# A change to a kernel

A Trainium2 kernel in Tile. Each change is traced through the code before it is run; then its result is given, and at the end why.

## The inputs

From the reference program:

~~~python
D_MODEL = 1024
BATCH = 1
SEQ = 1024
DEPTH = 1
CHUNK = 64
CONV_WIDTH = D_MODEL
CONV_GROUPS = 16
CONV_K = 3
LRU_WIDTH = D_MODEL
LRU_HEADS = 16
LRU_HEAD_DIM = LRU_WIDTH // LRU_HEADS
LRU_CONV_K = 4
LRU_C = 8.0
D_FF = ((-(-8 * D_MODEL // 3)) + 255) // 256 * 256
RMS_EPS = 1e-6
IN_WIDTHS = (CONV_WIDTH, CONV_WIDTH, CONV_WIDTH, LRU_WIDTH, LRU_WIDTH, D_MODEL, D_MODEL)
IN_TOTAL = sum(IN_WIDTHS)
SPLIT_POINTS = tuple(int(v) for v in np.cumsum(IN_WIDTHS)[:-1])
kernel_name = "hybrid_shortconv_rglru_gated_merge"
_drawn_inputs = setup_inputs
def setup_inputs(seed: int = 0) -> dict:
    key = jax.random.key(seed)
    ks = jax.random.split(key, 24)
    f32 = jnp.float32
    nrm = lambda k, shape, fan_in: jax.random.normal(k, shape, f32) * (fan_in ** -0.5)
    x = jax.random.normal(ks[0], (BATCH, SEQ, D_MODEL), f32)
    ln1_g = 1.0 + 0.02 * jax.random.normal(ks[1], (DEPTH, D_MODEL), f32)
    w_in = nrm(ks[2], (DEPTH, D_MODEL, IN_TOTAL), D_MODEL)
    conv_a_w = nrm(ks[3], (DEPTH, CONV_K, CONV_WIDTH), CONV_K)
    conv_b_w = nrm(ks[4], (DEPTH, LRU_CONV_K, LRU_WIDTH), LRU_CONV_K)
    conv_b_b = 0.02 * jax.random.normal(ks[5], (DEPTH, LRU_WIDTH), f32)
    lru_wa = nrm(ks[6], (DEPTH, LRU_HEADS, LRU_HEAD_DIM, LRU_HEAD_DIM), LRU_HEAD_DIM)
    lru_ba = 0.02 * jax.random.normal(ks[7], (DEPTH, LRU_WIDTH), f32)
    lru_wx = nrm(ks[8], (DEPTH, LRU_HEADS, LRU_HEAD_DIM, LRU_HEAD_DIM), LRU_HEAD_DIM)
    lru_bx = 0.02 * jax.random.normal(ks[9], (DEPTH, LRU_WIDTH), f32)
    u = jax.random.uniform(ks[10], (DEPTH, LRU_WIDTH), f32, 0.9, 0.999)
    s = u ** (1.0 / LRU_C)
    lru_lambda = jnp.log(s) - jnp.log1p(-s)
    w_out_a = nrm(ks[11], (DEPTH, CONV_WIDTH, D_MODEL), CONV_WIDTH)
    w_out_b = nrm(ks[12], (DEPTH, LRU_WIDTH, D_MODEL), LRU_WIDTH)
    gate_bias = 0.02 * jax.random.normal(ks[13], (DEPTH, 2, D_MODEL), f32)
    w_o = nrm(ks[14], (DEPTH, D_MODEL, D_MODEL), D_MODEL)
    ln2_g = 1.0 + 0.02 * jax.random.normal(ks[15], (DEPTH, D_MODEL), f32)
    w_ffn_gate = nrm(ks[16], (DEPTH, D_MODEL, D_FF), D_MODEL)
    w_ffn_up = nrm(ks[17], (DEPTH, D_MODEL, D_FF), D_MODEL)
    w_ffn_down = nrm(ks[18], (DEPTH, D_FF, D_MODEL), D_FF)
    final_g = 1.0 + 0.02 * jax.random.normal(ks[19], (D_MODEL,), f32)
    return {"x": x, "ln1_g": ln1_g, "w_in": w_in, "conv_a_w": conv_a_w,
            "conv_b_w": conv_b_w, "conv_b_b": conv_b_b, "lru_wa": lru_wa,
            "lru_ba": lru_ba, "lru_wx": lru_wx, "lru_bx": lru_bx,
            "lru_lambda": lru_lambda, "w_out_a": w_out_a, "w_out_b": w_out_b,
            "gate_bias": gate_bias, "w_o": w_o, "ln2_g": ln2_g,
            "w_ffn_gate": w_ffn_gate, "w_ffn_up": w_ffn_up,
            "w_ffn_down": w_ffn_down, "final_g": final_g}
def setup_inputs(seed=0):
    import zlib
    import numpy as np
    out = dict(_drawn_inputs(seed))
    spreads = {}
    factors = {'ln1_g': 2.743,
     'lru_ba': 59.662,
     'lru_bx': 54.703,
     'gate_bias': 8.0,
     'ln2_g': 12.072,
     'final_g': 8.047,
     'conv_b_b': 4.791}
    for name, (base, spread) in spreads.items():
        noise = np.random.default_rng([zlib.crc32(name.encode()), seed]).standard_normal(out[name].shape)
        drawn = base * np.exp(spread * noise) if base else spread * noise
        out[name] = __import__('jax').numpy.asarray(drawn.astype(out[name].dtype))
    for name, factor in factors.items():
        out[name] = (out[name] * factor).astype(out[name].dtype)
    return out
~~~

## The kernel

This version passes the check below.

~~~python
from collections import deque
from contextlib import ExitStack
import concourse.bass as bass
import concourse.tile as tile
from concourse import mybir
from concourse._compat import with_exitstack
from concourse.masks import make_identity
F32 = mybir.dt.float32
F32R = mybir.dt.float32r
AF = mybir.ActivationFunctionType
ALU = mybir.AluOpType
P = 128
T = 1024
D = 1024
KT = D // P
HN = 512
H0, H1 = slice(0, HN), slice(HN, T)
NFF = 22
EPS = 1e-6
NF, NW, NRAW, NSUM, NS, NT = 28, 6, 6, 3, 5, 10
LEAD = 5
PRIO = 400
GROUPS = ((0, 3), (3, 3), (6, 3))
LAST = 18
PIECES = ((0, 512), (512, 256), (768, 256))
V_CA, V_CB, V_CBB, V_BA, V_BX, V_LAM = 0, 24, 56, 64, 72, 80
V_GA, V_GB, V_G1, V_G2, V_GF = 88, 96, 104, 112, 120
NV = 128
PRODS = {
    "P1": ("A11", "B11", "a", True),
    "P5": ("S1", "T1", "c", True),
    "P6": ("S2", "T2", "b", False),
    "P2": ("A12", "B21", "a", False),
    "P7": ("S3", "T3", "b", False),
    "P4": ("A22", "T4", "b", False),
    "P3": ("S4", "B22", "c", False),
}
FORMS = ("B11", "T1", "T2", "B21", "T3", "T4", "B22")
@with_exitstack
def trunk(ctx: ExitStack, tc: tile.TileContext, xT, w_first, w_std, w_more, w_in, w_ob, w_oa, w_o, w_gu, wd0, wd1, wd2, w_dl,
          lru, vec, out):
    nc = tc.nc
    cp = ctx.enter_context(tc.tile_pool(name="cp", bufs=1))
    sb = ctx.enter_context(tc.tile_pool(name="sb", bufs=1))
    dr = ctx.enter_context(tc.tile_pool(name="dr", bufs=1, space=bass.MemoryType.DRAM))
    pp = ctx.enter_context(tc.tile_pool(name="pp", bufs=2, space=bass.MemoryType.PSUM))
    cnt = [0]
    def nm(s):
        cnt[0] += 1
        return f"{s}{cnt[0]}"
    def form(s):
        return sb.tile([P, 2, HN], F32R, tag="f", name=nm(s), bufs=NF)
    def wide(s, dt=F32):
        return sb.tile([P, T], dt, tag="f", name=nm(s), bufs=NF)
    def wtile(s):
        return sb.tile([P, 2, HN], F32R, tag="w", name=nm(s), bufs=NW)
    def raw_t(s):
        return sb.tile([P, HN], F32, tag="raw", name=nm(s), bufs=NRAW)
    def sum_t(s, dt=F32):
        return sb.tile([P, HN], dt, tag="sum", name=nm(s), bufs=NSUM)
    pool = {"s": tc.tile_pool(name="lp", bufs=1)}
    pool["now"] = pool["s"].__enter__()
    def second_pool():
        tick(1000)
        pool["s"].__exit__(None, None, None)
        pool["now"] = ctx.enter_context(tc.tile_pool(name="vp", bufs=1))
        pool["late"] = True
    def half(s, dt=F32):
        if "late" in pool:
            return sum_t(s, dt)
        return pool["now"].tile([P, HN], dt, tag="s", name=nm(s), bufs=NS)
    def late_t(s):
        return pool["now"].tile([P, T], F32, tag="v", name=nm(s), bufs=2)
    def tt(s):
        return sb.tile([P, T], F32, tag="t", name=nm(s), bufs=NT)
    def bank(tag):
        return pp.tile([P, HN], F32, tag=tag, name=nm("ps" + tag), bufs=2)
    sc = cp.tile([P, NV], F32, name="sc")
    nc.gpsimd.dma_start(sc, vec)
    ones_r = cp.tile([P, P], F32R, name="ones_r")
    nc.vector.memset(ones_r.bitcast(F32), 1.0)
    epst = cp.tile([P, 1], F32, name="epst")
    nc.vector.memset(epst, EPS)
    def col(base, c):
        return sc[:, base + c : base + c + 1]
    def split(src, hi, lo):
        nc.scalar.activation(hi, src, AF.Copy)
        nc.vector.tensor_sub(lo, src, hi.bitcast(F32))
    def split_w(src, s, n=HN):
        w = wtile(s)
        split(src, w[:, 0, :n], w[:, 1, :n])
        return w
    def mm(o, l, r, start, stop):
        nc.tensor.matmul(o, lhsT=l, rhs=r, start=start, stop=stop, skip_group_check=True)
    def sum_split(S, banks, tile_of):
        for h, b in zip((H0, H1), banks):
            hi, lo = tile_of("shi"), tile_of("slo")
            split(S[:, h], hi, lo)
            for i, s in enumerate((lo, hi)):
                mm(b, ones_r, s, i == 0, i == 1)
    def rstd(pst, R, v, y):
        n = pst.shape[-1]
        if n > 256:
            nc.scalar.activation(y, pst, AF.Ln, scale=1.0 / D, bias=epst[:, 0:1])
            nc.scalar.activation(y, y, AF.Exp, scale=-0.5)
        else:
            nc.scalar.activation(y, pst, AF.Sqrt, scale=1.0 / D, bias=epst[:, 0:1])
        nc.vector.tensor_scalar(v, pst, 1.0 / D, EPS, op0=ALU.mult, op1=ALU.add)
        if n <= 256:
            nc.vector.reciprocal(y, y)
        nc.vector.tensor_mul(v, v, y)
        nc.vector.scalar_tensor_tensor(v, v, -0.5, y, op0=ALU.mult, op1=ALU.mult)
        nc.vector.scalar_tensor_tensor(R, v, 1.5, y, op0=ALU.add, op1=ALU.mult)
    def form_steps(y, F, qs):
        def keep(n, q, src):
            f = form(n.lower())
            split(src, f[:, 0, :], f[:, 1, :])
            F[n][q] = f
        def b11(q):
            a, b = y[2 * q], y[2 * q + 1]
            keep("B11", q, a[:, H0])
            nc.vector.tensor_sub(a[:, H0], a[:, H0], a[:, H1])
        def b21(q):
            a, b = y[2 * q], y[2 * q + 1]
            keep("B21", q, b[:, H0])
            nc.vector.tensor_sub(b[:, H0], b[:, H0], a[:, H0])
        def t2(q):
            a, b = y[2 * q], y[2 * q + 1]
            nc.vector.tensor_add(a[:, H0], b[:, H1], a[:, H0])
            keep("T2", q, a[:, H0])
        def t1(q):
            keep("T1", q, y[2 * q][:, H0])
        def t3(q):
            a, b = y[2 * q], y[2 * q + 1]
            nc.vector.tensor_sub(a[:, H1], a[:, H1], b[:, H1])
            keep("T3", q, a[:, H1])
        def t4(q):
            keep("T4", q, y[2 * q + 1][:, H0])
        def b22(q):
            keep("B22", q, y[2 * q + 1][:, H1])
        return [[lambda q=q, f=f: f(q) for q in qs] for f in (b11, t1, t2, b21, t3, t4, b22)]
    seq = []
    class Pair:
        def __init__(self, w, F, nk, ev, c11=None):
            self.w, self.F, self.nk, self.ev, self.c11 = w, F, nk, ev, c11
            self.wf = {}
            self.raw = None
            self.classic = self.lone = False
            self.banks = {}
            self.before, self.after = {}, {}
    def add_stage(pairs, late=False):
        for i, p in enumerate(pairs):
            plist.append(p)
            full = [(p, x, 0, p.nk) for x in ("P1", "P5", "P6", "P2", "P7")]
            prev = add_stage.prev
            end = [] if prev is None else [(prev, x, 0, prev.nk) for x in ("P4", "P3")]
            if late and i < 2:
                p.classic, p.lone = True, i == 0
                part = [(p, x, 0, p.nk - 1) for x in ("P1", "P5", "P6")]
                if i == 0:
                    seq.extend(part[:2] + end[:1] + part[2:] + end[1:])
                else:
                    seq.extend(part)
                    for o in pairs[:2]:
                        seq.extend((o, x, o.nk - 1, o.nk) for x in ("P1", "P5", "P6"))
                    a, b = ([(o, x, 0, o.nk) for x in ("P2", "P7")] for o in pairs[:2])
                    seq.extend(a + b[:1] + end + b[1:])
            elif end:
                seq.extend(full[:2] + end[:1] + full[2:3] + end[1:] + full[3:])
            else:
                seq.extend(full)
            add_stage.prev = p
    add_stage.prev = None
    plist = []
    def end_stages():
        seq.extend((add_stage.prev, x, 0, add_stage.prev.nk) for x in ("P4", "P3"))
    def load_w(p):
        if p.raw is not None:
            return
        p.raw, p.sums = {}, {}
        order = ("A11", "A21", "A22", "A12") if p.lone else ("A11", "A22", "A21", "A12")
        for n in order:
            i = ("A11", "A12", "A21", "A22").index(n)
            p.raw[n] = raw_t("raw")
            nc.sync.dma_start(p.raw[n][:, : p.nk * P], p.w[:, i].rearrange("p k m -> p (k m)"))
    def left_form(p, x):
        n = PRODS[x][0]
        if n in p.wf:
            return
        c = p.nk * P
        load_w(p)
        if n == "A11" and p is not plist[-1]:
            load_w(plist[plist.index(p) + 1])
        r, s = p.raw, p.sums
        def add(t, a, b, n=n):
            nc.vector.tensor_add(t[:, :c], a[:, :c], b[:, :c])
            s[n] = t
        if n == "S1":
            add(sum_t("s"), r["A21"], r["A22"])
        if n == "S2":
            add(s["S1"], s["S1"], r["A11"])
        if n == "S4":
            add(s["S2"], s["S2"], r["A12"])
        if n == ("S2" if p.lone else "S3"):
            add(sum_t("s"), r["A11"], r["A21"], "S3")
        p.wf[n] = split_w((s[n] if n in s else r[n])[:, :c], "w" + n.lower(), c)
    bg = deque()
    def tick(n=1):
        for _ in range(n):
            if bg:
                bg.popleft()()
    def product(p, x, k0, k1):
        wn, bn, tag, opens = PRODS[x]
        if tag not in p.banks:
            p.banks[tag] = bank(tag)
        b, w = p.banks[tag], p.wf[wn]
        for k in range(k0, k1):
            f = p.F[bn][k]
            for n, (i, j) in enumerate(((1, 0), (0, 1), (0, 0))):
                mm(b, w[:, i, k * P : (k + 1) * P], f[:, j, :],
                   (opens or p.classic and x == "P6") and k == 0 and n == 0, k == p.nk - 1 and n == 2)
    def read_banks(p, x):
        b = p.banks
        if x == "P1":
            p.t = tt("ca"), tt("cb")
            if p.classic:
                nc.scalar.activation(p.t[1][:, H0], b["a"], AF.Copy)
            else:
                b["b"] = bank("b")
                nc.scalar.activation(b["b"], b["a"], AF.Copy, scale=-1.0)
        t0, t1 = p.t
        if x == "P5" and not p.classic:
            nc.scalar.activation(t1[:, H1], b["c"], AF.Copy)
        if x == "P6":
            if p.classic:
                nc.vector.tensor_sub(t0[:, H1], b["b"], t1[:, H0])
            else:
                nc.scalar.activation(t0[:, H1], b["b"], AF.Copy)
        if x == "P2":
            if p.c11:
                p.c11(0, t0[:, H0], b["a"])
            else:
                nc.scalar.activation(t0[:, H0], b["a"], AF.Copy)
        if x == "P7":
            if p.classic:
                nc.vector.tensor_sub(t1[:, H1], b["b"], t1[:, H0])
                nc.vector.tensor_sub(t1[:, H1], t1[:, H1], b["c"])
            else:
                nc.vector.tensor_sub(t1[:, H1], b["b"], t1[:, H1])
        if x == "P4":
            if p.classic:
                nc.vector.tensor_sub(t1[:, H0], b["b"], t1[:, H0])
            elif p.c11:
                p.c11(1, t1[:, H0], b["b"])
            else:
                nc.scalar.activation(t1[:, H0], b["b"], AF.Copy)
        if x == "P3":
            nc.vector.tensor_sub(t0[:, H1], b["c"], t0[:, H1])
    def evacuate(p, x):
        with tc.high_priority(offset=PRIO):
            read_banks(p, x)
        if x == "P3":
            p.ev(*p.t)
    def new_forms(nk=4):
        return {n: [None] * nk for n in FORMS}
    def at_last(pair, y, F, qs):
        early = 2 if len(qs) < len(F["B11"]) else 4
        for i, group in enumerate(form_steps(y, F, qs)):
            x = ("P5", "P5", "P2" if early == 2 else "P6", "P2", "P7", "P4", "P3")[i]
            if i < 2:
                group, rest = group[:early], group[early:]
                pair.after.setdefault("P2", []).extend(rest)
            pair.after.setdefault(x, []).extend(group)
    dsa = [dr.tile([P, T], F32, name=f"dsa{c}") for c in range(KT)]
    dsb = [dr.tile([P, T], F32, name=f"dsb{c}") for c in range(KT)]
    dya = [dr.tile([P, T], F32, name=f"dya{c}") for c in range(KT)]
    dyb = [dr.tile([P, T], F32, name=f"dyb{c}") for c in range(KT)]
    dmb = [dr.tile([P, T], F32, name=f"dmb{c}") for c in range(KT)]
    dx2 = [dr.tile([P, T], F32, name=f"dx2{c}") for c in range(KT)]
    dmi = [dr.tile([P, T], F32, name=f"dmi{c}") for c in range(NFF)]
    lam = sc[:, V_LAM : V_LAM + 8]
    sp = cp.tile([P, 8], F32, name="sp")
    e1 = cp.tile([P, 8], F32, name="e1")
    e2 = cp.tile([P, 8], F32, name="e2")
    e3 = cp.tile([P, 8], F32, name="e3")
    cpos = cp.tile([P, 8], F32, name="cpos")
    cneg = cp.tile([P, 8], F32, name="cneg")
    def softplus():
        nc.scalar.activation(e1, lam, AF.Abs)
        nc.scalar.activation(e1, e1, AF.Exp, scale=-1.0)
        nc.gpsimd.tensor_scalar(e2, e1, 2.0, None, op0=ALU.add)
        nc.vector.reciprocal(e2, e2)
        nc.gpsimd.tensor_mul(e1, e1, e2)
        nc.gpsimd.tensor_mul(e2, e1, e1)
        nc.gpsimd.tensor_scalar(e3, e2, 2.0 / 17, 2.0 / 15, op0=ALU.mult, op1=ALU.add)
        for d in (13, 11, 9, 7, 5, 3, 1):
            nc.gpsimd.tensor_mul(e3, e3, e2)
            nc.gpsimd.tensor_scalar(e3, e3, 2.0 / d, None, op0=ALU.add)
        nc.gpsimd.tensor_mul(e3, e3, e1)
        nc.gpsimd.tensor_scalar(sp, lam, -1.0, 0.0, op0=ALU.mult, op1=ALU.max)
        nc.gpsimd.tensor_add(sp, sp, e3)
        nc.gpsimd.tensor_scalar(cpos, sp, 8.0, None, op0=ALU.mult)
        nc.gpsimd.tensor_scalar(cneg, sp, -8.0, None, op0=ALU.mult)
    def conv_taps(u, src, base, nk, which=None):
        for k in which or range(nk - 1):
            sh = nk - 1 - k
            nc.vector.scalar_tensor_tensor(
                u[:, sh:], src[:, : T - sh], base(k), u[:, sh:], op0=ALU.mult, op1=ALU.add
            )
    hs = [None] * KT
    def lru_steps(c, xb):
        st = {}
        def conv():
            u = tt("u")
            st["u"] = u
            nc.scalar.activation(u, xb, AF.Identity, scale=col(V_CB + 24, c), bias=col(V_CBB, c))
            conv_taps(u, xb, lambda k: col(V_CB + 8 * k, c), 4, (0,))
        def conv2():
            conv_taps(st["u"], xb, lambda k: col(V_CB + 8 * k, c), 4, (1, 2))
        def weights():
            r = raw_t("lraw")
            nc.sync.dma_start(r[:, : 2 * P], lru[c].rearrange("p g m -> p (g m)"))
            w = pool["now"].tile([P, 2, 2 * P], F32R, tag="lw", name=nm("lw"), bufs=1)
            split(r[:, : 2 * P], w[:, 0], w[:, 1])
            st["w"] = w[:, 0], w[:, 1]
        def gates(h):
            u = st["u"]
            if h is H0:
                weights()
            hi, lo = st["uh"] = half("uh", F32R), half("ul", F32R)
            split(u[:, h], hi, lo)
        def gates2(h):
            (hi, lo), (whi, wlo) = st["uh"], st["w"]
            bs = bank("x"), bank("x")
            for g, b in enumerate(bs):
                gs = slice(g * P, (g + 1) * P)
                for n, (l, r) in enumerate(((wlo, hi), (whi, lo), (whi, hi))):
                    mm(b, l[:, gs], r, n == 0, n == 2)
            r, i = half("r"), half("i")
            nc.scalar.activation(r, bs[0], AF.Sigmoid, bias=col(V_BA, c))
            nc.scalar.activation(i, bs[1], AF.Sigmoid, bias=col(V_BX, c))
            st["r"], st["i"] = r, i
        def decay(h):
            r = st["r"]
            a, w = half("aa"), half("w")
            nc.scalar.activation(a, r, AF.Exp, scale=cneg[:, c : c + 1])
            nc.scalar.activation(r, r, AF.Tanh, scale=cpos[:, c : c + 1])
            nc.scalar.activation(w, a, AF.Square)
            nc.gpsimd.tensor_mul(st["i"], st["i"], st["u"][:, h])
            nc.vector.scalar_tensor_tensor(w, w, 1.0, r, op0=ALU.add, op1=ALU.mult)
            nc.scalar.activation(w, w, AF.Sqrt)
            st["a"], st["b"] = a, w
        def scan(h):
            u, a, w = st["u"], st["a"], st["b"]
            nc.vector.tensor_mul(w, w, st["i"])
            init = 0.0 if h is H0 else u[:, HN - 1 : HN]
            nc.vector.tensor_tensor_scan(u[:, h], a, w, init, op0=ALU.mult, op1=ALU.add)
            if h is H1:
                hs[c] = u
        return [conv, conv2, lambda: gates(H0), lambda: gates2(H0), lambda: decay(H0), lambda: scan(H0),
                lambda: gates(H1), lambda: gates2(H1), lambda: decay(H1), lambda: scan(H1)]
    def ev_xb(q):
        def f(t0, t1):
            for c, t in ((2 * q, t0), (2 * q + 1, t1)):
                bg.extend(lru_steps(c, t))
        return f
    def ev_g(q):
        def f(t0, t1):
            for t in (t0, t1):
                nc.scalar.activation(t[:, H1], t[:, H1], AF.Gelu_apprx_tanh)
            def step(c, t):
                nc.vector.tensor_mul(t, t, hs[c])
                nc.gpsimd.dma_start(dyb[c], t)
            bg.extend(lambda c=c, t=t: step(c, t) for c, t in ((2 * q, t0), (2 * q + 1, t1)))
        return f
    def gate_done(c, t, base, dst):
        nc.scalar.activation(t, t, AF.Sigmoid, bias=col(base, c))
        nc.gpsimd.dma_start(dst[c], t)
    def ev_gate(q, base, dst):
        def f(t0, t1):
            for i, t in enumerate((t0, t1)):
                nc.scalar.activation(t[:, H1], t[:, H1], AF.Sigmoid, bias=col(base, 2 * q + i))
                nc.gpsimd.dma_start(dst[2 * q + i], t)
        return f
    def c11_act(func, base=None, q=0):
        def f(i, dst, src):
            if base is None:
                nc.scalar.activation(dst, src, func)
            else:
                nc.scalar.activation(dst, src, func, bias=col(base, 2 * q + i))
        return f
    cx = {}
    def ev_c(q):
        def f(t0, t1):
            cx[q] = t0, t1
        return f
    def ev_x(q):
        def f(t0, t1):
            def step(i, t):
                c, s = 2 * q + i, cx[q][i]
                nc.vector.tensor_mul(s, s, t)
                nc.scalar.activation(t, s, AF.Copy, scale=col(V_CA + 16, c))
            def step2(i, t):
                conv_taps(t, cx[q][i], lambda k: col(V_CA + 8 * k, 2 * q + i), 3)
                if i == 1:
                    cx[q] = t0, t1
            for i, t in enumerate((t0, t1)):
                bg.append(lambda i=i, t=t: step(i, t))
                bg.append(lambda i=i, t=t: step2(i, t))
        return f
    def ev_b(q):
        def f(t0, t1):
            def step(i, t):
                nc.vector.tensor_mul(t, t, cx[q][i])
                nc.gpsimd.dma_start(dya[2 * q + i], t)
            bg.extend(lambda i=i, t=t: step(i, t) for i, t in enumerate((t0, t1)))
        return f
    xs, wfs, h1 = [], [], []
    std = [[bank(t), bank(t)] for t in "abc"]
    sums = [bank("x"), bank("x")]
    for _ in range(10):
        nc.tensor.matmul(sums[0][:, :P], lhsT=ones_r, rhs=ones_r, start=True, stop=True)
    raws = []
    def load_first(k):
        x = tt("x")
        src = xT[k * P : (k + 1) * P, :]
        r = raw_t("raw")
        if k == 0:
            nc.sync.dma_start(x[:, H0], src[:, H0])
            nc.scalar.dma_start(r[:, : 3 * P], w_first[k])
            nc.sync.dma_start(x[:, H1], src[:, H1])
        else:
            nc.sync.dma_start(r[:, : 3 * P], w_first[k])
            nc.sync.dma_start(x, src)
        xs.append(x)
        raws.append(r)
    def std_mm(k, w, cols, banks):
        hi, lo = h1[k]
        for h, b in zip((H0, H1), banks):
            for n, (l, r) in enumerate(((1, hi), (0, lo), (0, hi))):
                r2 = r if n != 1 else lo
                mm(b, w[:, l, cols], (hi, lo, hi)[n][:, h], k == 0 and n == 0, k == KT - 1 and n == 2)
    LAG = 2
    S = wide("S")
    def small(s, dt=F32):
        return pool["now"].tile([P, HN], dt, tag="s", name=nm(s), bufs=NS)
    def first_mm(k):
        for n in range(3):
            std_mm(k, wfs[k], slice(n * P, (n + 1) * P), std[n])
    load_first(0)
    load_first(1)
    for k in range(KT):
        if k + 2 < KT:
            load_first(k + 2)
        x = xs[k]
        wfs.append(split_w(raws[k][:, : 3 * P], "wf", 3 * P))
        hi, lo = wide("h", F32R), wide("h", F32R)
        for hh in ((H0, H1) if k == 0 else (slice(0, T),)):
            nc.scalar.activation(hi[:, hh], x[:, hh], AF.Copy, scale=col(V_G1, k))
            nc.vector.scalar_tensor_tensor(
                lo[:, hh], x[:, hh], col(V_G1, k), hi[:, hh].bitcast(F32), op0=ALU.mult, op1=ALU.subtract
            )
        h1.append((hi, lo))
        if k == 0:
            nc.scalar.activation(S, x, AF.Square)
        else:
            for hh in (H0, H1):
                sq = small("sq")
                nc.scalar.activation(sq, x[:, hh], AF.Square)
                nc.vector.tensor_add(S[:, hh], S[:, hh], sq)
        if k == KT - 1:
            R = tt("R")
            sum_split(S, sums, lambda s: small(s, F32R))
            for h, b in zip((H0, H1), sums):
                rstd(b, R[:, h], small("v"), small("y"))
        if k >= LAG:
            first_mm(k - LAG)
    for k in range(KT - LAG, KT):
        first_mm(k)
    def std_out(c, banks):
        for h, b in zip((H0, H1), banks):
            g = small("sg")
            nc.vector.tensor_mul(g, b, R[:, h])
            nc.scalar.activation(g, g, AF.Sigmoid, bias=col(V_GA, c))
            nc.gpsimd.dma_start(dsa[c][:, h], g)
    def std_w(src, n=HN):
        r = raw_t("raw")
        nc.sync.dma_start(r[:, :n], src)
        return split_w(r[:, :n], "ws", n)
    w4 = [std_w(w_std[:, 4 * i : 4 * i + 4].rearrange("p k m -> p (k m)")) for i in range(2)]
    for c in (1, 2):
        std_out(c, std[c])
    last = [bank("b"), bank("b")]
    for k in range(KT):
        std_mm(k, w4[k // 4], slice((k % 4) * P, (k % 4 + 1) * P), last)
    more = [[bank(t), bank(t)] for t in "cx"]
    w5 = [std_w(w_more[i]) for i in range(4)]
    for k in range(KT):
        for n in range(2):
            std_mm(k, w5[k // 2], slice((2 * (k % 2) + n) * P, (2 * (k % 2) + n + 1) * P), more[n])
    F1 = new_forms()
    for k in range(KT):
        nc.vector.scalar_tensor_tensor(xs[k], xs[k], col(V_G1, k), R, op0=ALU.mult, op1=ALU.mult)
    std_out(3, last)
    std_out(0, std[0])
    steps = form_steps(xs, F1, range(4))
    softplus()
    pairs = []
    n_in = [0]
    def proj(ev, c11=None):
        pairs.append(Pair(w_in[n_in[0]], F1, 4, ev, c11))
        n_in[0] += 1
    for q in range(4):
        proj(ev_xb(q))
        proj(ev_c(q))
        proj(ev_x(q))
        proj(ev_b(q))
        proj(ev_g(q), c11_act(AF.Gelu_apprx_tanh))
    for q in range(3, 4):
        proj(ev_gate(q, V_GA, dsa), c11_act(AF.Sigmoid, V_GA, q))
    for q in range(4):
        proj(ev_gate(q, V_GB, dsb), c11_act(AF.Sigmoid, V_GB, q))
    add_stage(pairs)
    first_pair = pairs[0]
    def loads_before(pair, x, src, n0, n1, into):
        def f():
            for c in range(n0, n1):
                t = tt("y")
                nc.gpsimd.dma_start(t, src[c])
                into[c - n0] = t
        pair.before.setdefault(x, []).append(f)
    F2, y2 = new_forms(), [None] * KT
    pairs[-3].before.setdefault("P1", []).append(second_pool)
    loads_before(pairs[-2], "P7", dyb, 0, KT, y2)
    pairs[-1].before.setdefault("P1", []).append(lambda: at_last(pairs[-1], y2, F2, range(4)))
    def loaded(src, c0):
        ts = late_t("ld"), late_t("ld")
        for i, t in enumerate(ts):
            nc.gpsimd.dma_start(t, src[c0 + i])
        return ts
    def ev_ob(q):
        def f(t0, t1):
            def step(i, t, s):
                nc.vector.tensor_mul(t, t, s)
                nc.gpsimd.dma_start(dmb[2 * q + i], t)
            ls = loaded(dsb, 2 * q)
            bg.append(lambda: None)
            bg.extend(lambda i=i, t=t, s=s: step(i, t, s) for i, (t, s) in enumerate(zip((t0, t1), ls)))
        return f
    pb = [Pair(w_ob[q], F2, 4, ev_ob(q)) for q in range(4)]
    add_stage(pb)
    F3, y3 = new_forms(), [None] * KT
    loads_before(pb[-2], "P7", dya, 0, KT, y3)
    pb[-1].before.setdefault("P1", []).append(lambda: at_last(pb[-1], y3, F3, range(4)))
    mg = [None] * KT
    F4 = new_forms()
    def ev_oa(q):
        def f(t0, t1):
            s = loaded(dsa, 2 * q)
            for i, t in enumerate((t0, t1)):
                nc.vector.tensor_mul(t, t, s[i])
            s = loaded(dmb, 2 * q)
            for i, t in enumerate((t0, t1)):
                nc.vector.tensor_add(t, t, s[i])
                mg[2 * q + i] = t
            if q == 3:
                for group in form_steps(mg, F4, (3,)):
                    for g in group:
                        g()
        return f
    pa_ = [Pair(w_oa[q], F3, 4, ev_oa(q)) for q in range(4)]
    add_stage(pa_)
    pa_[-1].before.setdefault("P1", []).append(lambda: at_last(pa_[-1], mg, F4, range(3)))
    F5, h2, S2 = new_forms(), [None] * KT, {}
    def ev_o(q):
        def f(t0, t1):
            xs_ = loaded([xT[m * P : (m + 1) * P, :] for m in range(KT)], 2 * q)
            for i, (t, x) in enumerate(zip((t0, t1), xs_)):
                m = 2 * q + i
                nc.vector.tensor_add(x, x, t)
                nc.scalar.activation(t, x, AF.Copy, scale=col(V_G2, m))
                h2[m] = t
                nc.gpsimd.dma_start(dx2[m], x)
                if m == 0:
                    S2[0] = pool["now"].tile([P, T], F32, name="S2")
                def squares(m, x):
                    for h in (H0, H1):
                        if m == 0:
                            nc.scalar.activation(S2[0][:, h], x[:, h], AF.Square)
                        else:
                            sq = sum_t("sq")
                            nc.scalar.activation(sq, x[:, h], AF.Square)
                            nc.vector.tensor_add(S2[0][:, h], S2[0][:, h], sq)
                bg.append(lambda m=m, x=x: squares(m, x))
            if q == 3:
                for group in form_steps(h2, F5, (3,)):
                    for g in group:
                        g()
        return f
    po = [Pair(w_o[q], F4, 4, ev_o(q)) for q in range(4)]
    add_stage(po, late=True)
    po[-1].before.setdefault("P1", []).append(lambda: at_last(po[-1], h2, F5, range(3)))
    gs = {}
    def norm2():
        S, st = S2[0], {}
        def parts():
            st["hi"], st["lo"] = (pool["now"].tile([P, T], F32R, tag="v", name=nm(s), bufs=2) for s in ("nh", "nl"))
            split(S, st["hi"], st["lo"])
        def sums():
            st["b"] = bank("x"), bank("x")
            for h, b in zip((H0, H1), st["b"]):
                for i, s in enumerate((st["lo"], st["hi"])):
                    mm(b, ones_r, s[:, h], i == 0, i == 1)
        def root():
            st["y"] = y = late_t("ny")
            for h, b in zip((H0, H1), st["b"]):
                nc.scalar.activation(y[:, h], b, AF.Ln, scale=1.0 / D, bias=epst[:, 0:1])
        def root2():
            st["v"] = v = late_t("nv")
            nc.scalar.activation(st["y"], st["y"], AF.Exp, scale=-0.5)
            for h, b in zip((H0, H1), st["b"]):
                nc.vector.tensor_scalar(v[:, h], b, 1.0 / D, EPS, op0=ALU.mult, op1=ALU.add)
        def newton():
            v, y = st["v"], st["y"]
            nc.vector.tensor_mul(v, v, y)
            nc.vector.scalar_tensor_tensor(v, v, -0.5, y, op0=ALU.mult, op1=ALU.mult)
        def newton2():
            nc.vector.scalar_tensor_tensor(S, st["v"], 1.5, st["y"], op0=ALU.add, op1=ALU.mult)
        bg.extend((parts, sums, root, root2, newton, newton2))
    def ev_fg(i):
        def f(t0, t1):
            gs[i] = t0, t1
            def silu(t):
                for h in (H0, H1):
                    nc.vector.tensor_mul(t[:, h], t[:, h], S2[0][:, h])
                nc.scalar.activation(t, t, AF.Silu)
            def scale(t):
                nc.vector.tensor_mul(t, t, S2[0])
            bg.extend(lambda g=g, t=t: g(t) for g in (silu, scale) for t in (t0, t1))
        return f
    def ev_fu(i):
        def f(t0, t1):
            def step(n, t):
                nc.vector.tensor_mul(t, t, gs[i][n])
                nc.gpsimd.dma_start(dmi[2 * i + n], t)
            bg.extend(lambda n=n, t=t: step(n, t) for n, t in enumerate((t0, t1)))
        return f
    pf = []
    for i in range(NFF // 2):
        pf.append(Pair(w_gu[2 * i], F5, 4, ev_fg(i)))
        pf.append(Pair(w_gu[2 * i + 1], F5, 4, ev_fu(i)))
    add_stage(pf, late=True)
    pf[1].after.setdefault("P6", []).append(norm2)
    x2 = [None] * KT
    NL = NFF - LAST
    ml, mids, wl = [None] * NL, [None] * NL, [None] * KT
    prev = pf
    pds = []
    for gi, ((q0, n), w) in enumerate(zip(GROUPS, (wd0, wd1, wd2))):
        F, y = new_forms(n), [None] * (2 * n)
        def ev_d(q, gi=gi):
            def f(t0, t1):
                def step(m, t, s):
                    nc.vector.tensor_add(t, t, s)
                    if gi < len(GROUPS) - 1:
                        nc.gpsimd.dma_start(dx2[m], t)
                    else:
                        x2[m] = t
                ls = loaded(dx2, 2 * q)
                fs = [lambda m=2 * q + i, t=t, s=s: step(m, t, s) for i, (t, s) in enumerate(zip((t0, t1), ls))]
                if gi < len(GROUPS) - 1:
                    bg.append(lambda: None)
                    bg.extend(fs)
                else:
                    for g in fs:
                        g()
            return f
        loads_before(prev[-2], "P7", dmi, 2 * q0, 2 * (q0 + n), y)
        if gi == len(GROUPS) - 1:
            loads_before(prev[-1], "P6", dmi, LAST, NFF, ml)
        prev[-1].before.setdefault("P1", []).append(
            lambda p=prev[-1], y=y, F=F, n=n: at_last(p, y, F, range(n)))
        pds.append([Pair(w[q], F, n, ev_d(q)) for q in range(4)])
        add_stage(pds[-1])
        prev = pds[-1]
    end_stages()
    def mid_split(j):
        hi, lo = wide("mh", F32R), wide("ml", F32R)
        split(ml[j], hi, lo)
        mids[j] = hi, lo
    def wl_split(m):
        r = raw_t("raw")
        nc.sync.dma_start(r, w_dl[m])
        wl[m] = form("wl")
        split(r, wl[m][:, 0], wl[m][:, 1])
    for j in range(NL):
        pds[-1][0].after.setdefault(("P7", "P4", "P3", "P3")[j], []).append(lambda j=j: mid_split(j))
    for m in range(KT):
        x = ("P1", "P5", "P5", "P6", "P6", "P2", "P2", "P7")[m]
        pds[-1][-1].after.setdefault(x, []).append(lambda m=m: wl_split(m))
    ones_f = ones_r.bitcast(F32)
    parts = {}
    class Piece:
        def __init__(self, o, n):
            self.o, self.n = o, n
            self.xs, self.sq, self.steps = [], [], []
        def product(self, m, tag):
            o, n = self.o, self.n
            p = bank(tag)[:, :n]
            for i in range(NL):
                hi, lo = mids[i]
                for z, (l, r) in enumerate(((1, hi), (0, lo), (0, hi))):
                    mm(p, wl[m][:, l, i * P : (i + 1) * P], r[:, o : o + n], i == 0 and z == 0, i == NL - 1 and z == 2)
            x = x2[m][:, o : o + n]
            nc.vector.tensor_add(x, x, p)
            self.xs.append(x)
            q = wide("sq")[:, :n]
            nc.scalar.activation(q, x, AF.Square)
            self.sq.append(q)
            if 2 < m < 6 if o + n == T else m > 1:
                nc.vector.tensor_add(self.sq[0], self.sq[0], self.sq.pop(1))
        def norm(self):
            n = self.n
            q = bank("x")
            if n > 256:
                q = q[:, :n]
                for i, s in enumerate(self.sq):
                    mm(q, ones_f, s, i == 0, i == len(self.sq) - 1)
                y, v, t = (wide("r")[:, :n] for _ in range(3))
                rstd(q, y, v, t)
            else:
                with tc.high_priority(offset=PRIO):
                    y = self.by_tokens(q)
            self.steps = [lambda m=m: self.step(m, y) for m in range(KT)]
        def by_tokens(self, q):
            n = self.n
            nb = n // P
            for b in range(nb):
                for i, s in enumerate(self.sq):
                    mm(q[:, b : b + 1], s[:, b * P : (b + 1) * P], ones_f[:, :1], i == 0, i == len(self.sq) - 1)
            r, v, t = (cp.tile([P, nb], F32, name=nm("r")) for _ in range(3))
            rstd(q[:, :nb], r, v, t)
            dg = wide("dg")[:, :n]
            for b in range(nb):
                nc.vector.tensor_scalar(dg[:, b * P : (b + 1) * P], ident, r[:, b : b + 1], None, op0=ALU.mult)
            R = bank("a" if self is parts[-1] else "x")[:, :n]
            mm(R, ones_f, dg, True, True)
            return R
        def step(self, m, R):
            o, n = self.o, self.n
            if m % 2 == 0:
                self.tile = wide("o")
            i = m % 2
            dst = self.tile[:, i * n : (i + 1) * n]
            nc.vector.scalar_tensor_tensor(dst, self.xs[m], col(V_GF, m), R, op0=ALU.mult, op1=ALU.mult)
            if i:
                dma = nc.sync if m % 4 == 1 else nc.scalar
                dma.dma_start(
                    out[(m - 1) * P : (m + 1) * P, o : o + n].rearrange("(i p) t -> p i t", p=P),
                    self.tile[:, : 2 * n].rearrange("p (i t) -> p i t", i=2),
                )
    parts = [Piece(*a) for a in PIECES]
    def ahead(ms):
        def f():
            for m in ms:
                parts[0].product(m, "ax"[m % 2])
        return f
    pds[-1][-1].after.setdefault("P7", []).append(ahead((0, 1)))
    pds[-1][-1].after.setdefault("P4", []).append(ahead((2, 3)))
    for group in steps[:2]:
        for g in group:
            g()
    for x, group in zip(("P1", "P5", "P6", "P2", "P7"), steps[2:]):
        first_pair.after.setdefault(x, []).extend(group)
    first_pair.after["P1"].insert(0, lambda: std_out(4, more[0]))
    first_pair.after["P1"].insert(1, lambda: std_out(5, more[1]))
    order = [(p, x) for p, x, k0, k1 in seq]
    wi = [0]
    def feed(upto):
        while wi[0] < min(upto, len(order)):
            left_form(*order[wi[0]])
            wi[0] += 1
    feed(LEAD + 1)
    for i, (p, x, k0, k1) in enumerate(seq):
        if k0 == 0:
            for f in p.before.pop(x, ()):
                f()
        product(p, x, k0, k1)
        if k1 == p.nk:
            evacuate(p, x)
        feed(i + 2 + LEAD)
        if k1 == p.nk:
            for f in p.after.pop(x, ()):
                f()
        tick(1)
    ident = wide("ident")[:, :P]
    make_identity(nc, ident)
    for i, p in enumerate(parts):
        for m in range(len(p.xs), KT):
            p.product(m, "bca"[m % 3])
            if i and m == 2:
                parts[i - 1].norm()
            for d in parts[:i]:
                if d.steps:
                    d.steps.pop(0)()
    for p in parts:
        if p is parts[-1]:
            p.norm()
        for f in p.steps:
            f()
def kernel(x, ln1_g, w_in, conv_a_w, conv_b_w, conv_b_b, lru_wa, lru_ba, lru_wx, lru_bx, lru_lambda,
           w_out_a, w_out_b, gate_bias, w_o, ln2_g, w_ffn_gate, w_ffn_up, w_ffn_down, final_g):
    import numpy as np
    import concourse.bacc as bacc
    from concourse.bass_utils import run_bass_kernel_spmd
    def cols(a):
        a = np.asarray(a)
        return a.reshape(-1, KT, P).transpose(2, 0, 1).reshape(P, -1)
    def chunks(w):
        w = np.asarray(w)
        k, n = w.shape
        return w.reshape(k // P, P, n // P, P).transpose(2, 1, 0, 3)
    def paired(w, tiles, k0=0, nk=None):
        w = w[np.asarray(tiles)]
        nk = w.shape[2] // 2 if nk is None else nk
        w = w[:, :, 2 * k0 : 2 * (k0 + nk)]
        w = w.reshape(-1, 2, P, nk, 2, P).transpose(0, 2, 1, 4, 3, 5)
        return np.ascontiguousarray(w).reshape(-1, P, 4, nk, P)
    vec = np.concatenate(
        [cols(a) for a in (conv_a_w[0], conv_b_w[0], conv_b_b[0], lru_ba[0], lru_bx[0], lru_lambda[0],
                           gate_bias[0], ln1_g[0], ln2_g[0], final_g)], axis=1)
    wi = chunks(w_in[0])
    C_B, C_C, C_X, C_XB, C_G, C_GA, C_GB = range(0, 56, 8)
    first = np.ascontiguousarray(wi[C_GA : C_GA + 3].transpose(2, 1, 0, 3)).reshape(KT, P, 3 * P)
    tiles = []
    for q in range(4):
        for c in (C_XB, C_C, C_X, C_B, C_G):
            tiles += [c + 2 * q, c + 2 * q + 1]
    tiles += list(range(C_GA + 6, C_GA + 8)) + list(range(C_GB, C_GB + 8))
    wg, wu, wd = chunks(w_ffn_gate[0]), chunks(w_ffn_up[0]), chunks(w_ffn_down[0])
    pg, pu = paired(wg, range(NFF)), paired(wu, range(NFF))
    wdl = wd[:, :, LAST:]
    wa, wx = np.asarray(lru_wa)[0], np.asarray(lru_wx)[0]
    lru = np.zeros((KT, P, 2, P), wa.dtype)
    for c in range(KT):
        for g, w in enumerate((wa, wx)):
            lru[c, :64, g, :64] = w[2 * c]
            lru[c, 64:, g, 64:] = w[2 * c + 1]
    arrays = {
        "xT": np.ascontiguousarray(np.asarray(x)[0].T),
        "w_first": first,
        "w_std": np.ascontiguousarray(wi[C_GA + 3]),
        "w_more": np.ascontiguousarray(wi[C_GA + 4 : C_GA + 6].reshape(2, P, 4, 2, P).transpose(2, 1, 3, 0, 4)).reshape(4, P, 4 * P),
        "w_in": paired(wi, tiles),
        "w_ob": paired(chunks(w_out_b[0]), range(KT)),
        "w_oa": paired(chunks(w_out_a[0]), range(KT)),
        "w_o": paired(chunks(w_o[0]), range(KT)),
        "w_gu": np.ascontiguousarray(np.stack([pg, pu], axis=1)).reshape(NFF, P, 4, 4, P),
        "wd0": paired(wd, range(KT), *GROUPS[0]),
        "wd1": paired(wd, range(KT), *GROUPS[1]),
        "wd2": paired(wd, range(KT), *GROUPS[2]),
        "w_dl": np.ascontiguousarray(wdl).reshape(KT, P, -1),
        "lru": lru,
        "vec": np.ascontiguousarray(vec),
    }
    nc = bacc.Bacc("TRN2", target_bir_lowering=False, num_devices=1)
    args = [nc.dram_tensor(f"in_{n}", a.shape, mybir.dt.from_np(a.dtype), kind="ExternalInput").ap()
            for n, a in arrays.items()]
    o = nc.dram_tensor("out_0", (D, T), F32, kind="ExternalOutput").ap()
    with tile.TileContext(nc) as tc:
        trunk(tc, *args, o)
    r = run_bass_kernel_spmd(nc, [{f"in_{n}": a for n, a in arrays.items()}], core_ids=[0])
    return np.ascontiguousarray(r.results[0]["out_0"].T)[None]
~~~

## The check

Each version is built for the chip and then run in the instruction-level simulator with its race detector on. The run must end, and the outputs must be finite and agree with the reference within bounds. A version can fail by a data race, a semaphore race, a deadlock, NaN or inf, wrong values, a read of memory that it has not written, or a refusal by the build. The simulator fills memory that was never written with NaN and refuses most reads of bytes that still belong to an earlier tile. Tile gives a tile its slot at its first write; tiles of one tag take their slots in the order in which the code first writes them, while other ready work may be reordered; a deadlock over slots is found when the kernel is built. The race detector takes semaphore waits and drains, with what follows from them, as order. Queue order serves between TensorE's matmuls and transposes, except in the row-tile case below; on another engine it does not order a compute instruction's write after an earlier compute instruction's read, whatever the distance. It also counts as data races, when nothing orders them, two engines on one PSUM bank and 32-partition quadrant, reads included; two matmuls from different row tiles of one tiling mode into one bank and quadrant; and two Pool instructions in which different Q7 cores both read or both write the same 16 partitions, the cores being counted from each operand's start partition. A wait on an engine's compute instruction covers its earlier compute instructions. Most reads of SBUF or PSUM bytes last written under another tensor's name are refused, padding included.

## Change 1, to the kernel above

~~~diff
--- before.py
+++ after.py
@@ -35,6 +35,7 @@
     "P4": ("A22", "T4", "b", False),
     "P3": ("S4", "B22", "c", False),
 }
+LAST_READ = {"P2": (0, 0), "P7": (1, 1), "P4": (1, 0), "P3": (0, 1)}
 FORMS = ("B11", "T1", "T2", "B21", "T3", "T4", "B22")
 @with_exitstack
 def trunk(ctx: ExitStack, tc: tile.TileContext, xT, w_first, w_std, w_more, w_in, w_ob, w_oa, w_o, w_gu, wd0, wd1, wd2, w_dl,
@@ -138,7 +139,26 @@
             keep("T4", q, y[2 * q + 1][:, H0])
         def b22(q):
             keep("B22", q, y[2 * q + 1][:, H1])
+        if qs is None:
+            return keep
         return [[lambda q=q, f=f: f(q) for q in qs] for f in (b11, t1, t2, b21, t3, t4, b22)]
+    def last_row(y, F, q, i, h):
+        keep = form_steps(y, F, None)
+        a, b = y[2 * q], y[2 * q + 1]
+        if (i, h) == (0, H0):
+            keep("B11", q, a[:, H0])
+        if (i, h) == (1, H0):
+            keep("B21", q, b[:, H0])
+        if (i, h) == (0, H1):
+            nc.vector.tensor_sub(a[:, H0], a[:, H0], a[:, H1])
+            keep("T1", q, a[:, H0])
+            nc.vector.tensor_add(a[:, H0], b[:, H1], a[:, H0])
+            keep("T2", q, a[:, H0])
+            nc.vector.tensor_sub(a[:, H1], a[:, H1], b[:, H1])
+            keep("T3", q, a[:, H1])
+            nc.vector.tensor_sub(b[:, H0], b[:, H0], a[:, H0])
+            keep("T4", q, b[:, H0])
+            keep("B22", q, b[:, H1])
     seq = []
     class Pair:
         def __init__(self, w, F, nk, ev, c11=None):
@@ -148,6 +168,7 @@
             self.classic = self.lone = False
             self.banks = {}
             self.before, self.after = {}, {}
+            self.block = None
     def add_stage(pairs, late=False):
         for i, p in enumerate(pairs):
             plist.append(p)
@@ -156,15 +177,16 @@
             end = [] if prev is None else [(prev, x, 0, prev.nk) for x in ("P4", "P3")]
             if late and i < 2:
                 p.classic, p.lone = True, i == 0
-                part = [(p, x, 0, p.nk - 1) for x in ("P1", "P5", "P6")]
+                part = [(p, x, 0, p.nk - (x != "P1")) for x in ("P1", "P5", "P6")]
                 if i == 0:
                     seq.extend(part[:2] + end[:1] + part[2:] + end[1:])
                 else:
                     seq.extend(part)
+                    a, b = ([(o, x, 0, o.nk) for x in ("P2", "P7")] for o in pairs[:2])
+                    seq.extend(a[:1])
                     for o in pairs[:2]:
-                        seq.extend((o, x, o.nk - 1, o.nk) for x in ("P1", "P5", "P6"))
-                    a, b = ([(o, x, 0, o.nk) for x in ("P2", "P7")] for o in pairs[:2])
-                    seq.extend(a + b[:1] + end + b[1:])
+                        seq.extend((o, x, o.nk - 1, o.nk) for x in ("P5", "P6"))
+                    seq.extend(a[1:] + b[:1] + end + b[1:])
             elif end:
                 seq.extend(full[:2] + end[:1] + full[2:3] + end[1:] + full[3:])
             else:
@@ -259,7 +281,10 @@
     def evacuate(p, x):
         with tc.high_priority(offset=PRIO):
             read_banks(p, x)
-        if x == "P3":
+            if p.block and x in LAST_READ:
+                i, h = LAST_READ[x]
+                p.block(i, (H0, H1)[h], p.t[i])
+        if x == "P3" and not p.block:
             p.ev(*p.t)
     def new_forms(nk=4):
         return {n: [None] * nk for n in FORMS}
@@ -563,12 +588,30 @@
             for i, t in enumerate((t0, t1)):
                 nc.vector.tensor_add(t, t, s[i])
                 mg[2 * q + i] = t
-            if q == 3:
-                for group in form_steps(mg, F4, (3,)):
-                    for g in group:
-                        g()
-        return f
+        return f
+    def by_blocks(pair, load, use):
+        order = [(0, H0), (1, H1), (1, H0), (0, H1)]
+        got = {}
+        def more(n):
+            if n < len(order):
+                v = got[n] = late_t("lb")
+                load(*order[n], v)
+        def block(i, h, t):
+            n = order.index((i, h))
+            use(i, h, t, got[n])
+            more(n + 2)
+        pair.block = block
+        pair.before.setdefault("P5", []).append(lambda: (more(0), more(1)))
+    def oa_load(i, h, v):
+        nc.gpsimd.dma_start(v[:, H0], dsa[6 + i][:, h])
+        nc.gpsimd.dma_start(v[:, H1], dmb[6 + i][:, h])
+    def oa_use(i, h, t, v):
+        mg[6 + i] = t
+        nc.vector.tensor_mul(t[:, h], t[:, h], v[:, H0])
+        nc.vector.tensor_add(t[:, h], t[:, h], v[:, H1])
+        last_row(mg, F4, 3, i, h)
     pa_ = [Pair(w_oa[q], F3, 4, ev_oa(q)) for q in range(4)]
+    by_blocks(pa_[3], oa_load, oa_use)
     add_stage(pa_)
     pa_[-1].before.setdefault("P1", []).append(lambda: at_last(pa_[-1], mg, F4, range(3)))
     F5, h2, S2 = new_forms(), [None] * KT, {}
@@ -592,12 +635,23 @@
                             nc.scalar.activation(sq, x[:, h], AF.Square)
                             nc.vector.tensor_add(S2[0][:, h], S2[0][:, h], sq)
                 bg.append(lambda m=m, x=x: squares(m, x))
-            if q == 3:
-                for group in form_steps(h2, F5, (3,)):
-                    for g in group:
-                        g()
         return f
     po = [Pair(w_o[q], F4, 4, ev_o(q)) for q in range(4)]
+    def o_load(i, h, v):
+        nc.gpsimd.dma_start(v[:, H0], xT[(6 + i) * P : (7 + i) * P, h])
+    def o_use(i, h, t, v):
+        m, x = 6 + i, v[:, H0]
+        h2[m] = t
+        nc.vector.tensor_add(x, x, t[:, h])
+        nc.scalar.activation(t[:, h], x, AF.Copy, scale=col(V_G2, m))
+        last_row(h2, F5, 3, i, h)
+        nc.gpsimd.dma_start(dx2[m][:, h], x)
+        def square():
+            sq = v[:, H1]
+            nc.scalar.activation(sq, x, AF.Square)
+            nc.vector.tensor_add(S2[0][:, h], S2[0][:, h], sq)
+        bg.append(square)
+    by_blocks(po[3], o_load, o_use)
     add_stage(po, late=True)
     po[-1].before.setdefault("P1", []).append(lambda: at_last(po[-1], h2, F5, range(3)))
     gs = {}
~~~

### Trace

1. The diff in order.
 - `LAST_READ` maps P2, P7, P4, P3 to (tile, half).
 - `form_steps` with `qs is None` returns `keep`. `last_row` writes the forms of one row half by half (tag "f", 28 slots).
 - `Pair.block` is a new field.
 - `add_stage(late=True)`: the first two pairs run P1 over all k, and P2 of the first pair moves ahead of the P5/P6 tails (banks a, b, c).
 - `evacuate` calls `p.block`, and skips `p.ev` for such pairs.
 - `ev_oa` loses its q == 3 forms. `by_blocks` takes "lb" tiles through `late_t` (tag "v", `bufs=2`).
 - `oa_load`/`oa_use` serve `pa_[3]`; `o_load`/`o_use` serve `po[3]`, with a `square` in `bg` that adds into `S2[0]`. `ev_o` loses its q == 3 forms.

2. `last_row` algebra. The old order gives B11=a0, T1=a0-a1, T2=b1+T1, B21=b0, T3=a1-b1, T4=b0-T2, B22=b1. The new code keeps B11 at (0,H0) and B21 at (1,H0). At (0,H1) it forms T1, T2, T3, then b0-T2, then B22. At (0,H0) `b` is None but unused. Slices compare by value, so `order.index` yields 0..3. The values agree.

3. Are the halves final when the block uses them? `pa_[3]` and `po[3]` are neither classic nor given c11. P2 copies bank a to t0 H0; P7 finishes t1 H1; P4 copies to t1 H0; P3 finishes t0 H1. Each later product leaves the halves already used alone. Final.

4. Late stage. `po[0]` P1 now runs k=0..3 before `pa_[3]` P4, so it needs F4 B11[3]. That is kept at `pa_[3]` P2, earlier in `seq`, and B11[2] comes in that product's `after`. `po[0]` P2 needs B21[3], kept at `pa_[3]` P4, also earlier. Bank a: P1 stops, is copied to t1 H0, then P2 accumulates with no new start. P6's evacuation still follows P1's, and P7's follows P6's. Closed.

5. Weight tiles. The order of first `left_form` calls is unchanged, because the tail entries find their form present. At `po[0]` P2 the live forms are S1, S2 of two pairs, A12 and, already made ahead, S3 of `po[0]`: six of six. It fits.

6. Form slots in the F3 to F4 turnover. Written by the end of `pa_[3]` P5: 4, against 8 released. By P2: 13 against 16. By P7: 16 against 20. By P4: 20 against 24. By P3: 28 against 28. The count closes.

7. Tag "v" at `pa_[3]`. `seq` there is `pa_[3]` P1, P5, `pa_[2]` P4, `pa_[3]` P6, `pa_[2]` P3, `pa_[3]` P2, P7. `more(0), more(1)` run before P5 and fill both slots with lb0 and lb1. Then `ev_oa(2)` asks for four v tiles: dsa[4], dsa[5], dmb[4], dmb[5]. Can lb0 and lb1 be released without them? Readers of lb0 are the mul and add on t0 H0 at P2, and B11[3] follows in tag "f" ahead of B11[2]. Readers of lb1 are the mul and add on t1 H1 at P7. Neither reads mg[4] or mg[5], and the P2/P7 matmuls use F3 forms. So both slots come free, the four loads follow, then lb2 and lb3. This stage gets through, late but without a cycle.

8. The same tag at `po[3]`. It is the fourth pair, so its order is the plain one: `po[3]` P1; before P5 the loads of lb0 (xT rows 768.., H0) and lb1 (xT rows 896.., H1); `po[2]` P4; `po[3]` P6; `po[2]` P3; `po[3]` P2. lb0 and lb1 hold both v slots. At `po[2]` P3, `ev_o(2)` calls `loaded(...)` for m=4 and m=5, two more v tiles that come third and fourth in first-write order. They cannot be written until lb0 or lb1 is released.

9. What releases lb0? Its accessors are the load, `tensor_add(x, x, t[:, h])`, the scaled copy, the store to `dx2[6]`, and then, from `bg`, `nc.scalar.activation(sq, x, AF.Square)` with `sq = v[:, H1]`, and `nc.vector.tensor_add(S2[0][:, h], S2[0][:, h], sq)`. The last reads lb0 and accumulates into S2 H0. Are the squares of m=4 and m=5 ahead of it in code?

10. `ev_o(2)` appends `squares(4)` and `squares(5)` to `bg` at `po[2]` P3. The block for (0,H0) appends its `square` at `po[3]` P2, later. `bg` is a FIFO (`popleft`), so m=4, m=5, then lb0's square are emitted. `squares(4)` does `tensor_add(S2[0][:, h], S2[0][:, h], sq)` for both halves, after squaring its `x`, which is the third v tile. lb0's add to S2 H0 reads what `squares(4)` and `squares(5)` wrote there, so it must follow them.

11. lb1's square, on (1,H1), is queued at `po[3]` P7 and adds into S2 H1, which also follows `squares(4)` and `squares(5)`. So both holders wait alike. The circle: load of m=4 needs a v slot; a slot needs the last reader of lb0 or lb1; that reader is an add to S2; that add needs the add of m=4; that add needs the load of m=4.

12. Could reordering open it? Tiles of one tag are first written in code order, so m=4 cannot take a slot before lb0 and lb1. The adds on S2 are true read-after-write chains, which no priority removes. S2 is a tile of its own, not in tag "v", so there is no third slot. At `pa_[3]` no such accumulator links the tiles, which is why step 7 closed and this does not.

13. Other new operands: GpSimd only issues plain same-dtype DMAs, the squares run on ScalarE in SBUF, and VectorE takes SBUF operands for the block work. Those are legal. The forecast is that the algebra and the new late order hold, while the two v slots at `po[3]` form a cycle with the S2 accumulation on every schedule, found when the kernel is built.

Verdict before the run: it deadlocks (chance of passing: 3 in 100).

### Result

The version deadlocked.

~~~text
DeadlockException: Deadlock detected!
Tile ld1099_6725 (needed by I-6727, InstDMACopy from kernel.py::564) is waiting for a slot of tag 'v' of pool 'vp' (bufs=2); all of that tag's slots are held by lb1084_6635, lb1085_6637.
Tile raw1119_6827 (needed by I-6828, InstDMACopy from kernel.py::207) is waiting for a slot of tag 'raw' of pool 'sb' (bufs=6); all of that tag's slots are held by raw1063_6500, raw1064_6502, raw1087_6653, raw1088_6655, raw1089_6657, raw1090_6659.
If the tiles on a line above must be live at the same time, raise bufs= for their tag or give some of them another tag.
  line 924, in kernel: with tile.TileContext(nc) as tc:
~~~

## Trying a fix

Steps 8 to 11 found it: lb1084 and lb1085 are the first two block tiles of `po[3]`, ld1099 is the x tile for m=4 that `ev_o(2)` loads, with `bufs=2`. The raw1119 line is likely a consequence. The repair must request the block tiles after `ev_o(2)` has asked for its own.

~~~diff
--- before.py
+++ after.py
@@ -602,5 +602,5 @@
             more(n + 2)
         pair.block = block
-        pair.before.setdefault("P5", []).append(lambda: (more(0), more(1)))
+        pair.before.setdefault("P2", []).append(lambda: (more(0), more(1)))
     def oa_load(i, h, v):
         nc.gpsimd.dma_start(v[:, H0], dsa[6 + i][:, h])
~~~

Before P2 the previous pair's P3 has passed, so m=4 and m=5 come first in tag v. Their squares need only older sums, so both slots come free for lb0 and lb1, whose squares follow in the same order as the tiles. P2 still finds its tile in `got`. `pa_[3]` moves likewise, with no accumulator in it. The f, t and w counts stay. The risk left is a fault in the new late order that the deadlock hid. Chance of passing: 85 in 100.

The patched version passed the check.

The pass confirms that requesting the block tiles at P2 removes the cycle in the check; the patched version was not run on a chip. The patch cures the fault. Asking later is not the only conceivable repair: the message also names more slots or another tag, and neither was tried. The patch gives up the early request: the first two `lb` loads no longer stand ahead of the pair's own P5 and P6 and the previous pair's P4 and P3. `by_blocks` moves them at `pa_[3]` too, where step 7 finds no cycle; a version moving only `po[3]`'s hook was not run.

## Why change 1 failed

The deciding rule is that tiles of one tag take slots in the order of their first writes, while the adds into `S2` are a read-after-write chain in the order of `bg`. The two orders must not oppose each other over the two slots of tag 'v'. Before the change, `ev_o(3)` loaded its tiles after those of `ev_o(2)`, and their squares followed in that same order.

On a chip. The build stops while the instructions are being ordered, so no program exists and nothing reaches a chip.

The trace in hindsight. The forecast was right. Steps 8 to 11 decided it: two v slots, `lb` tiles first, and a FIFO that places their `square` behind `squares(4)` and `squares(5)`.

The holders are `po[3]`'s tiles, so the earlier tiles of tag 'v', those of `pa_[3]` included, had already given up both slots; this bears out step 7's claim that `pa_[3]` gets through without a cycle. The patched version keeps the other hunks, so its pass supports the closings on the algebra, the late order and the form slots in steps 2 to 6.

To carry over. When a change moves loads earlier into a tag with few slots, list every use of those tiles, deferred ones included, and check whether any of them waits, through an accumulation or any other dependence, for a tile of the same tag that is first written later and can only get its slot from them.
